# A change to a kernel

A Trainium2 kernel in raw Bass. Each change is traced through the code before it is run; then its result is given, and at the end why.

## The inputs

From the reference program:

~~~python
D_MODEL = 1024
BATCH = 1
SEQ = 512
DEPTH = 2
EPS = 1e-6
NEG_INF = -1e30
FORCED_SCORE = 1e9
NSA_HEADS = 8
NSA_KV_GROUPS = 2
NSA_HEAD_DIM = 64
CMP_BLOCK = 32
CMP_STRIDE = 16
CMP_HIDDEN = 256
SEL_BLOCK = 64
SEL_TOP_N = 16
WINDOW = 512
NSA_Q_BLOCK = 64
MLA_HEADS = 8
MLA_Q_RANK = 256
MLA_KV_RANK = 128
MLA_NOPE_DIM = 64
MLA_ROPE_DIM = 32
MLA_V_DIM = 64
ROPE_THETA = 10000.0
ATTN_Q_BLOCK = 128
REL_BUCKETS = 32
REL_MAX_DIST = 128
CONV_WIDTH = 3
D_FF = 2816
N_EXPERTS = 8
TOP_K = 2
D_FF_EXPERT = 1408
MOE_ROW_BLOCK = 256
NSA_Q_W = NSA_HEADS * NSA_HEAD_DIM
NSA_KV_W = NSA_KV_GROUPS * NSA_HEAD_DIM
NSA_GATE_W = NSA_HEADS * 3
EVEN_IN_SIZES = (NSA_Q_W,) + (NSA_KV_W,) * 6 + (NSA_GATE_W, MLA_Q_RANK, MLA_KV_RANK, MLA_ROPE_DIM)
EVEN_IN_W = sum(EVEN_IN_SIZES)
MIX_OUT_W = NSA_HEADS * NSA_HEAD_DIM + MLA_HEADS * MLA_V_DIM
DEPTH_2 = 1
CHUNK = 64
D_MIX = D_MODEL
LRU_WIDTH = D_MIX // 4
LRU_HEADS = 4
LRU_HEAD_DIM = LRU_WIDTH // LRU_HEADS
CONV_WIDTH_2 = 4
def setup_inputs(seed=0):
    out = dict(first_inputs(seed))
    for name, value in second_inputs(seed + 1).items():
        if name != "x":
            out[name + "_2"] = value
    return out
def setup_inputs(seed=0):
    import zlib
    import numpy as np
    out = dict(_drawn_inputs(seed))
    spreads = {}
    factors = {'nsa_q_norm': 6.854,
     'nsa_k_norm': 3.498,
     'mla_cq_norm': 3.376,
     'mla_ckv_norm': 3.224,
     'mla_q_norm': 4.216,
     'mla_k_norm': 4.639,
     'moe_b_router': 2.858,
     'norm1_g_2': 3.114,
     'lru_ba_2': 64.0,
     'lru_bx_2': 22.343,
     'lru_norm_g_2': 15.873,
     'fox_qnorm_g_2': 7.646,
     'fox_knorm_g_2': 7.891,
     'fox_norm_g_2': 14.781,
     'rwkv_w2_2': 8.0,
     'rwkv_a0_2': 5.802,
     'rwkv_kk_2': 145.45,
     'rwkv_ka_2': 6.065,
     'rwkv_ln_g_2': 33.444,
     'rwkv_ln_b_2': 35.089,
     'norm2_g_2': 3.843,
     'router_gb_2': 36.051,
     'router_eb_2': 37.465,
     'conv_b_2': 2.739}
    for name, (base, spread) in spreads.items():
        noise = np.random.default_rng([zlib.crc32(name.encode()), seed]).standard_normal(out[name].shape)
        drawn = base * np.exp(spread * noise) if base else spread * noise
        out[name] = jnp.asarray(drawn.astype(out[name].dtype))
    for name, factor in factors.items():
        out[name] = (out[name] * factor).astype(out[name].dtype)
    return out
~~~

## The kernel

This version passes the check below. Parts that the changes do not touch are left out, as marked.

~~~python
import math
from contextlib import ExitStack, contextmanager
import numpy as np
import concourse.bass as bass
from concourse import mybir
F32 = mybir.dt.float32
F32R = mybir.dt.float32r
ALU = mybir.AluOpType
ACT = mybir.ActivationFunctionType
AX = mybir.AxisListType
P = 128
SEQ, DM = 512, 1024
NT = SEQ // P
# ... lines 14 to 30 left out
def bcast(ap, shape):
    return ap.to_broadcast(shape)
# ... lines 33 to 35 left out
def stay_busy(nc, C, n, bank=7):
    for _ in range(n):
        nc.tensor.matmul(C.PS[:, bank, 0:P], C.ident[:, :], C.ones[:, :], start=True, stop=True)
def norm_transpose(nc, C, x, gain, xnT, xs, name, loads=None, gain_loaded=None, clear=None, ahead=None):
    with ExitStack() as mem, stage(nc, name, "squared_a squared_v mean root rstd scaled turned placed") as (block, s):
        ss = mem.enter_context(nc.sbuf_tensor(name + "_ss", [P, 4, NT], F32))
        PS = C.PS
# ... lines 43 to 88 left out
def norm_route(nc, C, name, x, xs, xnT, gain, w, bias, score, n, loads, loaded, rows_kept, kept, constants):
    with ExitStack() as mem, stage(nc, name, "squared_a squared_v mean root rstd scaled turned placed_a placed_v logit kept by_token made") as (block, s):
        ss = mem.enter_context(nc.sbuf_tensor(name + "_ss", [P, 4, NT], F32))
        lg = mem.enter_context(nc.sbuf_tensor(name + "_lg", [n, SEQ], F32))
        PS = C.PS
# ... lines 94 to 117 left out
        def _(dve):
            for t in (2, 3):
                nc.vector.tensor_tensor_reduce(out=xnT[:, 2 * t:2 * t + 2].rearrange("p a b -> p (a b)"), in0=x[:, t], in1=x[:, t],
                                               scale=1.0, scalar=0.0, op0=ALU.mult, op1=ALU.add,
                                               accum_out=ss[:, 0, t:t + 1]).then_inc(s["squared_v"], 1)
# ... lines 123 to 142 left out
        def _(pe):
            def turn(t):
                pe.wait_ge(s["scaled"], t + 1)
                if t >= 3:
                    pe.wait_ge(s["placed_a"], t - 2)
                for k in range(KD):
                    ins = nc.tensor.transpose(PS[:, 2 * (t % 3) + k // 4, (k % 4) * P:(k % 4 + 1) * P],
                                              xs[:, t].rearrange("p (m k) -> p k m", k=KD)[:, k], C.ident[:, :])
                ins.then_inc(s["turned"], 1)
# ... lines 152 to 171 left out
def products(nc, C, name, jobs, ready=None, chained=False, loads=None):
    with stage(nc, name, "made taken steps") as (block, s):
        PS = C.PS
# ... lines 175 to 199 left out
def norm_features(nc, C, name, groups, eps=EPS):
# ... lines 201 to 203 left out
    with ExitStack() as mem, stage(nc, name, "squared summed logged rstd steps normed") as (block, s):
        sq = mem.enter_context(nc.sbuf_tensor(name + "_sq", [P, 4, SEQ], F32))
        rs = mem.enter_context(nc.sbuf_tensor(name + "_rs", [P, 2 * B, SEQ], F32))
        tt = mem.enter_context(nc.sbuf_tensor(name + "_tt", [P, 2, SEQ], F32))
        ec = mem.enter_context(nc.sbuf_tensor(name + "_eps", [P, 1], F32))
        PS = C.PS
        first = [0]
# ... lines 211 to 227 left out
        def _(act):
            act.wait_ge(s["squared"], 1)
            for batch in batches:
                for g in batch:
# ... lines 232 to 235 left out
                    nc.scalar.activation(rs[rows, g % (2 * B), 0:n], PS[rows, g % 8, 0:n], ACT.Ln,
                                         bias=ec[rows, 0:1], scale=1.0 / groups[g]["n"]).then_inc(s["logged"], 1)
                for g in batch:
                    rows, n = part(groups[g]["src"][0])
                    act.wait_ge(s["logged"], g + 1)
                    nc.scalar.activation(rs[rows, g % (2 * B), 0:n], rs[rows, g % (2 * B), 0:n], ACT.Exp,
                                         scale=-0.5).then_inc(s["rstd"], 1)
# ... lines 243 to 254 left out
        def _(dve):
# ... lines 256 to 270 left out
            for a in range(0, G, 2):
# ... lines 272 to 274 left out
                for g in gs:
                    rows, n = part(groups[g]["src"][0])
                    for src, gain, dst in zip(groups[g]["src"], groups[g]["gain"], groups[g]["dst"]):
# ... lines 278 to 298 stand in the diff
                loads(sp, s) if beside else loads(sp)
        if beside:
            @block.gpsimd
            def _(pool):
                beside.pool(pool, s)
# ... lines 304 to 452 stand in the diff
    (lh, ll), (rh, rl) = left, right
    nc.tensor.matmul(out, lh, rl, start=start, stop=False)
    nc.tensor.matmul(out, ll, rh, start=False, stop=False)
# ... lines 456 to 458 left out
    return nc.alloc_sbuf_tensor_at(name, shape, F32R, offset=nc.sbuf_base - size)
def f32(ap):
    return ap.bitcast(F32)
def load_projection(sp, w, source, come, ks):
    for k in ks:
        sp.dma_start(w[k], source[:, k]).then_inc(come[k], 16)
def add_projection(nc, C, name, yT, yL, w, wL, x, source, come, early):
    with ExitStack() as mem, stage(nc, name, "y_high w_high y_split w_split made") as (block, s):
        yH = mem.enter_context(nc.sbuf_tensor(name + "_yH", [P, KD, SEQ], F32R))
        wH = mem.enter_context(nc.sbuf_tensor(name + "_wH", [P, KD, DM], F32R))
        PS = C.PS
        outs = [(t, h) for t in range(NT) for h in range(2)]
        @block.sync
        def _(sp):
            load_projection(sp, w, source, come, range(early, KD))
        @block.scalar
        def _(act):
            for k in range(KD):
                nc.scalar.activation(yH[:, k], yT[:, k], ACT.Copy).then_inc(s["y_high"], 1)
# ... lines 478 to 503 left out
def split_features(nc, C, name, xnT, xL, xH, jobs, plain=(), chained=False, loads=None, wH=None):
# ... lines 505 to 509 left out
        PS = C.PS
# ... lines 511 to 580 left out
def gated_parts(nc, C, name, xnT, x, parts, F, wg, wu, wd):
# ... lines 582 to 589 left out
    with ExitStack() as mem:
        def sb(n, shape, dt=F32R):
            return mem.enter_context(nc.sbuf_tensor(name + n, shape, dt))
# ... lines 593 to 600 left out
        PS = C.PS
# ... lines 602 to 745 left out
        def sb(n, shape, dt=F32):
# ... lines 747 to 757 left out
        self.before, self.qi, self.slot, self.token = sb("_before", [P, P]), sb("_qi", [P, 16]), sb("_slot", [P, self.CAP]), mem.enter_context(self.nc.sbuf_tensor(name + "_token", [P, NT, 2], F32R))
        self.numbers = sb("_numbers", [P, NT, 2])
        self.full, self.index, self.low = sb("_full", [P, self.NE, 4]), sb("_index", [P, NT, n]), sb("_lowest", [P, NT, n])
# ... lines 761 to 777 left out
def plan_passes(nc, C, name, tiles, hits, token_rows, kept, pick, weigh, exps, busy, weights=None, token_weights=None, ring=None):
# ... lines 779 to 784 left out
        le, tf, place = sb("_le", [P, Q, NE], m2), sb("_tf", [P, Q], m2), sb("_place", [P, NT, NE], m2)
        own, at = sb("_own", [P, NC, NT, NE], m2), sb("_at", [P, NC, NT], m2)
# ... lines 787 to 791 left out
        PS = C.PS
# ... lines 793 to 937 left out
        self.R, self.AHEAD, self.CUT = 6, 2, 2 if NW else 1
# ... lines 939 to 953 left out
        flat, come = self.w[:, i % self.R, 0:self.size(i)], self.loaded[i % self.R]
# ... lines 955 to 970 left out
def sorted_passes(nc, C, name, x, xnT, ring, tiles, Q, NE, F, NW, OVER, V, least, weights, store_tile=None):
    table, dests, ids, x_come = tiles.table, tiles.dests, tiles.ids, tiles.x_come
    NF, HK, chunks, items = ring.NF, ring.HK, ring.chunks, ring.items
    R, AHEAD, CUT, size, w = ring.R, ring.AHEAD, ring.CUT, ring.size, ring.w
# ... lines 975 to 985 left out
    NI, S = len(items), 3 if OVER else 4
    after = lambda offset, last=NI - 1: {min(4 * c + offset, last): c for c in range(NC)}
# ... lines 988 to 1001 left out
        def sb(n, shape, dt=F32R):
# ... lines 1003 to 1020 left out
        PS, used = C.PS, s["used"]
# ... lines 1022 to 1047 left out
            def store(q, over):
                pool.wait_ge(s["o_act"], before(over)(q, NA, 1) + (NA if over else 1) + NA)
                pool.sem_inc(s["issued"], 1)
                pool.dma_start(go[q, 0:P], O[:, :]).then_inc(s["stored"], 16)
                for j in range(G if over else 0):
                    pool.dma_start(go[q, P:CAP, j * DM // G:(j + 1) * DM // G], Oo[j * OVER:(j + 1) * OVER, :]).then_inc(s["stored"], 16)
                pool.wait_ge(s["stored"], before(over)(q, 16 * NO, 16) + 16 * (NO if over else 1))
                pool.sem_inc(s["o_free"], 1)
# ... lines 1056 to 1130 left out
            pe.sem_inc(s["used"], S)
# ... lines 1132 to 1139 left out
                def turn(c):
                    f, width = chunks[c]
                    pe.wait_ge(s["hid"], q * NC + c + 1)
                    if c >= 2:
                        pe.wait_ge(s["hT_done"], q * NC + c - 1)
                    if over and c >= 1:
                        pe.wait_ge(s["hTo_done"], q * NC + c)
                    for i in range(width // P):
                        ins = nc.tensor.transpose(PS[:, 4 + c % 2, i * P:(i + 1) * P], h[:, c % 2, i * P:(i + 1) * P], C.ident[:, :])
                    ins.then_inc(s["turned"], 1)
                    if over:
                        pe.wait_ge(s["hid_over"], q * NC + c + 1)
                        if c >= 1:
                            pe.wait_ge(s["hT_done"], q * NC + c)
                        nc.tensor.transpose(PS[:, 4 + (c + 1) % 2, 0:P], ho[:, c % 2], C.ident[:, :]).then_inc(s["turned_over"], 1)
# ... lines 1155 to 1257 left out
                def place(c):
                    f, width = chunks[c]
                    act.wait_ge(s["turned"], q * NC + c + 1)
                    nc.scalar.activation(hTH[:, f // P:(f + width) // P].rearrange("p a b -> p (a b)"), PS[:, 4 + c % 2, 0:width],
                                         ACT.Copy).then_inc(s["hT_high"], 1)
# ... lines 1263 to 1428 left out
    C = Consts()
    C.PS = mem.enter_context(nc.psum_tensor("PS", [P, 8, 512], F32))
    C.ident = mem.enter_context(nc.sbuf_tensor("ident", [P, P], F32))
    C.ones = mem.enter_context(nc.sbuf_tensor("ones", [P, P], F32))
    C.ones64 = mem.enter_context(nc.sbuf_tensor("ones64", [P, P], F32))
    C.causal = mem.enter_context(nc.sbuf_tensor("causal", [P, P], F32))
    C.one = mem.enter_context(nc.sbuf_tensor("one", [P, 1], F32))
    C.root_of_one = mem.enter_context(nc.sbuf_tensor("root_of_one", [P, 1], F32))
    C.gains = mem.enter_context(nc.sbuf_tensor("gains", [P, 3, KD], F32))
    C.gains_come = nc.alloc_semaphore("gains_come")
# ... lines 1439 to 1443 left out
NH, HD = 8, 64
# ... lines 1445 to 1448 left out
MQK, ROT = 96, 32
# ... lines 1450 to 1464 left out
    half = ROT // 2
    inv = (np.float32(10000.0) ** (-np.arange(half, dtype=np.float32) / np.float32(half))).astype(np.float32)
# ... lines 1467 to 1470 left out
    turn = np.zeros((ROT, 2, P), np.float32)
# ... lines 1472 to 1484 left out
    rows = np.zeros((P, 9, 14), np.float32)
# ... lines 1486 to 1520 left out
def mixer_even(nc, C, D, x, xnT):
    with ExitStack() as mem:
        def sb(name, shape, m=mem):
            return m.enter_context(nc.sbuf_tensor("ev_" + name, shape, F32))
        yT = sb("yT", [P, 8, SEQ])
        yL = low_alias(nc, "ev_yT_low", [P, 8, SEQ])
        front = sb("front", [P, 4, DM])
# ... lines 1528 to 1530 left out
        vsw = front[:, 3].rearrange("p (t a n) -> p t a n", t=NT, a=2)
        come = [nc.alloc_semaphore(f"ev_wout{k}") for k in range(KD)]
        gate = sb("gate", [P, NT, 3 * NH])
        cq6 = sb("latent", [P, 4, SEQ])
        cq, ckv, kr = cq6[:, 0:2], cq6[:, 2], cq6[:, 3]
        vblk = sb("vblk", [P, 2, 4, HD])
        pcT = sb("pcT", [P, 2, SEQ])
        row_spread = low_alias(nc, "ev_row_spread", [P, 8, P])
        T = sb("T", [P, NH, 2 * P])
# ... lines 1540 to 1548 left out
            X = sb("X", [P, 2, 16, 2, 32], memB)
            w1, w2, pos = sb("w1", [P, 2, 16, 256], memB), sb("w2", [P, 2, 2, P], memB), sb("pos", [P, 2, 16], memB)
            hid, kcT = sb("hid", [P, 2, 2, 64], memB), sb("kcT", [P, 64], memB)
            pair, hid4 = sb("pair", [P, 2, P], memB), sb("hid4", [P, 2, 2, 4, 32], memB)
# ... lines 1553 to 1711 left out
        cosT, sinT, turn = sb("cos", [P, SEQ]), sb("sin", [P, SEQ]), sb("turn", [P, 2, P])
# ... lines 1713 to 1716 left out
        qz = xnT
        def fill(sp):
            for dst, src in ((cosT[:, :], D["rope_table"][0]), (sinT[:, :], D["rope_table"][1]),
                             (turn[64:96], D["rope_spread"].rearrange("p (a n) -> p a n", a=2)),
# ... lines 1721 to 1724 left out
            for k in range(2):
                src = D["mla_w_uq"][0, k * P:(k + 1) * P].rearrange("p (j e c) -> p e j c", e=2, c=MQK)
                sp.dma_start(uq[:, k, 0:SEQ].rearrange("p (h d) -> p h d", d=HD),
                             D["mla_w_uq"][0, k * P:(k + 1) * P].rearrange("p (h c) -> p h c", c=MQK)[:, :, 0:HD]).then_inc(loaded["mla"], 16)
                for e in range(2):
                    rope, turned = (uq[:, k, a + e * P:a + (e + 1) * P].rearrange("p (j d) -> p j d", d=ROT) for a in (SEQ, SEQ + 2 * P))
                    sp.dma_start(rope, src[:, e, :, HD:MQK]).then_inc(loaded["mla"], 16)
                    sp.dma_start(turned[:, :, 0:half], src[:, e, :, HD + half:MQK]).then_inc(loaded["mla"], 16)
                    sp.dma_start(turned[:, :, half:ROT], src[:, e, :, HD:HD + half]).then_inc(loaded["mla"], 16)
            for i in range(2):
                sp.dma_start(ukv[:, i * SEQ:(i + 1) * SEQ].rearrange("p (h d) -> p h d", d=HD),
                             D["mla_w_ukv"][0].rearrange("p (h c) -> p h c", c=P)[:, :, i * HD:(i + 1) * HD]).then_inc(loaded["mla"], 16)
            for slots in C.slots.values():
                sp.dma_start(slots.rearrange("(p a) o -> p (a o)", p=P), none[:, 0:slots.shape[0] // P]).then_inc(loaded["zero"], 16)
# ... lines 1739 to 1766 stand in the diff
                       [t[:, k] for t in (frontL, backL) for k in range(4)], x, wout, come, 4)
        nc.clear_and_free_semaphores(list(loaded.values()) + come)
        nc.all_engine_barrier(sem_only=True)
def norms_and_hidden(nc, C, groups, kc, vc, X, pos, pair, w1, hid, hid4, gate, gq, gm, flip, flip32, loaded, small, load_table, row_sum, row_whole, row_spread):
    srcs = [src for grp in groups for src in grp["src"]]
    high, low = slice(0, FSUMS), slice(LOW, FSUMS)
    by_act = range(0, len(srcs), 2)
    with ExitStack() as mem, stage(nc, "ev_hidden", "ready spread spread_high X_taken eps squared_a squared_p summed logged rstd steps roots rooted normed hid_made gelu sigmoid made") as (block, s):
        sq = mem.enter_context(nc.sbuf_tensor("ev_hidden_sq", [P, len(srcs), SEQ], F32))
        rs = mem.enter_context(nc.sbuf_tensor("ev_hidden_rs", [FSUMS, SEQ], F32))
        tt = mem.enter_context(nc.sbuf_tensor("ev_hidden_tt", [FSUMS, SEQ], F32))
        both = mem.enter_context(nc.sbuf_tensor("ev_hidden_both", [P, SEQ], F32R))
        ec = mem.enter_context(nc.sbuf_tensor("ev_hidden_eps", [P, 1], F32))
        PS = C.PS
        hids = [(v, a) for v in range(2) for a in range(2)]
        done = [0]
        for grp in groups:
            done.append(done[-1] + len(grp["src"]))
# ... lines 1785 to 1901 left out
def compressed_scores(nc, C, q, qz, kc_gain, kcT, hid, hid4, w2, vblk, T, Tr, TcT, flip, flip32, gate, pcT, none, loaded):
    with ExitStack() as mem, stage(nc, "ev_compressed", "keys keys_taken squared summed logged rstd steps normed turned_table values table_taken values_taken "
# ... lines 1904 to 1906 left out
        st, sc = sb("st", [P, 2, SEQ]), sb("sc", [P, 2, NT, 4, 32])
        sq, rs, tt, ec, m = sb("sq", [P, 64]), sb("rs", [P, 64]), sb("tt", [P, 64]), sb("ec", [P, 1]), sb("m", [P, 3, 32])
        PS = C.PS
        rows = sc[:, :, :, :, :].rearrange("p g t h c -> p (g t h) c")
# ... lines 1911 to 2017 left out
        qa, qb, ka, kb = sb("qa", [P, 2, SEQ]), sb("qb", [P, 2, SEQ]), sb("ka", [P, SEQ]), sb("kb", [P, SEQ])
        qo, ko = sb("qo", [P, 2, SEQ]), sb("ko", [P, 2, SEQ])
        rs, tt, ec = sb("rs", [SUMS, 2, SEQ]), sb("tt", [SUMS, 2, SEQ]), sb("ec", [P, 1])
        both = mem.enter_context(nc.sbuf_tensor("lh_both", [P, 2, SEQ], F32R))
        high, low = slice(0, SUMS), slice(LOW, SUMS)
        PS = C.PS
# ... lines 2024 to 2211 left out
        def sb(name, shape, m=mem):
            return m.enter_context(nc.sbuf_tensor("od_" + name, shape, F32))
        yT = sb("yT", [P, 8, SEQ])
        yL = low_alias(nc, "od_yT_low", [P, 8, SEQ])
        taps = sb("taps", [P, TAPS, 8])
        front = sb("front", [P, 4, DM])
        frontL = low_alias(nc, "od_front_low", [P, 4, DM])
        come = [nc.alloc_semaphore(f"od_wout{k}") for k in range(KD)]
        wout = D["od_w_out"][0].rearrange("(k p) n -> p k n", p=P)
# ... lines 2221 to 2255 left out
        jobs = []
# ... lines 2257 to 2263 left out
        back = sb("wout", [P, 4, DM])
# ... lines 2265 to 2281 left out
        def sb(name, shape, m=mem):
# ... lines 2283 to 2286 left out
        one, two, pair = sb("one", [P, NT, NE]), sb("two", [P, NT, NE]), sb("pair", [P, 5, NT])
# ... lines 2288 to 2327 left out
        def sb(name, shape, m=mem):
# ... lines 2329 to 2345 left out
            pair = sb("pair", [P, 5, NT], front)
# ... lines 2347 to 2391 left out
    xL, PS = C.xL, C.PS
# ... lines 2393 to 2404 left out
        def sb(n, shape, dt=F32):
# ... lines 2406 to 2409 left out
        sq, rs, tt, ec = sb("sq", [P, 4, SEQ]), sb("rs", [P, 4, SEQ]), xa[:, :, 0:SEQ], sb("eps", [P, 1])
# ... lines 2411 to 2685 left out
def mixer_second(nc, C, D, x, xnT):
    with ExitStack() as mem:
        def sb(name, shape, m=mem):
            return m.enter_context(nc.sbuf_tensor("s_" + name, shape, F32))
        yT = sb("yT", [P, 8, SEQ])
        yL = low_alias(nc, "s_yT_low", [P, 8, SEQ])
        pm = sb("pm", [P, 7, SEQ + 1])
        cols = {}
# ... lines 2694 to 2698 left out
        low = sb("low", [P, 3, RW])
# ... lines 2700 to 2704 left out
        fq, fk, fk_even, fv = (fox[:, 2 * i:2 * i + 2].rearrange("p a (b n) -> p (a b) n", n=SEQ) for i in range(4))
        fq_even, decay = sb("fq_even", [P, 4, SEQ], memF), sb("decay", [8, SEQ], memF)
        come = [nc.alloc_semaphore(f"s_wout{k}") for k in range(KD)]
        wout = D["w_out_2"][0].rearrange("(k p) n -> p k n", p=P)
# ... lines 2709 to 2725 left out
        with ExitStack() as memW:
# ... lines 2727 to 2740 left out
            norm_transpose(nc, C, x, C.gains[:, 2], xnT, yT[:, :, :].rearrange("p (t a) b -> p t (a b)", a=2), "s_norm",
                           first_pieces, (C.gains_come, 48), clear)
            second_inputs(nc, C, D, xnT, yL, win, W, WL, wfl, loaded, pieces, small, smalls, cols, taps, wa, wx, xa, ga,
                          fq, fq_even, fk, fk_even, fv, fl, pm, yT, decay)
        At, Bt, Kt, Rt, al, gl, bonus, rs, eLx, enL, eL = (
            memF.enter_context(nc.sbuf_tensor("rw_" + n, [P, 2, SEQ], F32)) for n in
            ("At", "Bt", "Kt", "Rt", "al", "gl", "bonus", "rs", "eLx", "enL", "eL"))
        masks, ocol, ec = sb("rw_masks", [P, 6, P], memF), sb("rw_ocol", [P, 2], memF), sb("rw_eps", [P, 1], memF)
        with ExitStack() as m:
# ... lines 2750 to 2762 stand in the diff
        memF.close()
        nc.clear_and_free_semaphores(list(loaded.values()) + come)
        nc.all_engine_barrier(sem_only=True)
class ThirdBranch:
    sems = "shifted mixed kk first_low gates opened summed_low glc rooted cum past grown unit scaled_b affine keyed bonused bonus_sum bonus_done steps_d steps_a steps_p squared normsum nlog nroot"
    def __init__(self, nc, C, pm, cols, low, yT, At, Bt, Kt, Rt, al, gl, bonus, rs, eLx, enL, eL, restart, ocol, ec, shift, loaded):
        self.nc, self.C, self.pm, self.p, self.cols, self.low = nc, C, pm, pm[:, :, 1:], cols, low
        self.yT = yT
        self.At, self.Bt, self.Kt, self.Rt, self.al, self.gl, self.bonus, self.rs = At, Bt, Kt, Rt, al, gl, bonus, rs
# ... lines 2772 to 2775 left out
    def sync(self, sp, s, masks, D):
        sp.dma_start(masks[:, :, :], D["wkv_masks"].rearrange("m p c -> p m c")).then_inc(self.loaded, 16)
        sp.dma_start(self.restart[:, :], D["chunk_restart"]).then_inc(self.loaded, 16)
    def pool(self, pool, s):
        g, p, flat = self.nc.gpsimd, self.p, self.flat
        def done(ins, name, n):
# ... lines 2782 to 2784 left out
        done(g.tensor_tensor(flat(self.bonus), flat(self.At), flat(self.At), ALU.mult), "kk", 3)
        pool.wait_ge(s["cum"], 2)
        done(g.tensor_tensor(flat(self.eLx), flat(self.eL), flat(self.enL), ALU.subtract), "past", 1)
        pool.wait_ge(s["unit"], 1)
        done(g.tensor_tensor(flat(self.Bt), flat(self.At), flat(self.al), ALU.mult), "scaled_b", 1)
        pool.wait_ge(s["affine"], 2)
        done(g.tensor_tensor(self.al[:, :, :], self.al[:, :, :], p[:, 2:4], ALU.mult), "keyed", 1)
# ... lines 2792 to 2795 left out
        for m in range(4):
            pool.wait_ge(s["stored"], m + 1)
# ... lines 2798 to 2801 left out
            g.tensor_tensor(self.squares[m], self.yT[:, 2 + m], self.yT[:, 2 + m], ALU.mult).then_inc(s["squared"], 1)
    def tensor(self, pe, s, u):
        t, PS, p, low, C = self.nc.tensor, self.C.PS, self.p, self.low, self.C
        if u == 0:
# ... lines 2806 to 2821 stand in the diff
            i = (u - 23) // 3
            pe.wait_ge(s["bonused"], i + 1)
# ... lines 2824 to 2830 stand in the diff
                ins = t.matmul(PS[:, 7, :], C.ones[:, :], self.squares[m], start=m == 0, stop=False)
            ins.then_inc(s["normsum"], 1)
    def tensor_end(self, pe, s):
# ... lines 2834 to 2837 left out
    def scalar(self, act, s, u):
        a, PS, flat, cols = self.nc.scalar, self.C.PS, self.flat, self.cols
        if u == 1:
            for n, (bank, dst, i, b) in enumerate(((5, self.enL, 0, "w0"), (6, self.enL, 1, "w0"), (7, self.al, 0, "a0"), (4, self.al, 1, "a0"))):
                act.wait_ge(s["first_low"], n + 1)
                a.activation(dst[:, i], PS[:, bank, :], ACT.Sigmoid, bias=cols[b][:, i:i + 1]).then_inc(s["gates"], 1)
# ... lines 2844 to 2850 stand in the diff
        if u == 11:
            a.activation(flat(self.enL), flat(self.eL), ACT.Exp, scale=-1.0).then_inc(s["grown"], 1)
        if u == 13:
            act.wait_ge(s["grown"], 2)
            a.activation(flat(self.eL), flat(self.eL), ACT.Exp).then_inc(s["grown"], 1)
    def scalar_end(self, act, s):
        act.wait_ge(s["normsum"], 2)
        act.wait_ge(s["unit"], 1)
        self.nc.scalar.activation(self.rs[:, 0], self.C.PS[:, 7, :], ACT.Ln, bias=self.ec[:, 0:1], scale=1.0 / FW).then_inc(s["nlog"], 1)
        act.wait_ge(s["nlog"], 1)
        self.nc.scalar.activation(self.rs[:, 0], self.rs[:, 0], ACT.Exp, scale=-0.5).then_inc(s["nroot"], 1)
    def vector(self, dve, s, u):
        v, PS, flat, cols, p = self.nc.vector, self.C.PS, self.flat, self.cols, self.p
        At, al, bonus = self.At, self.al, self.bonus
# ... lines 2865 to 2876 left out
        if u == 3:
            dve.wait_ge(s["gates"], 2)
            v.tensor_scalar(flat(self.enL), flat(self.enL), -math.exp(-0.5), None, ALU.mult).then_inc(s["steps_d"], 1)
# ... lines 2880 to 2886 stand in the diff
            v.tensor_tensor_scan(self.eL[:, u - 5], self.restart[:, :], self.enL[:, u - 5], 0.0, ALU.mult, ALU.add).then_inc(s["cum"], 1)
        if u == 9:
            dve.wait_ge(s["rooted"], 2)
            v.tensor_scalar(flat(self.rs), flat(self.rs), 1e-12, None, ALU.max).then_inc(s["steps_d"], 1)
        if u in (10, 11, 12, 13):
            dve.wait_ge(s["steps_d"], 3)
            part = self.rs[:, (u - 10) // 2, (u - 10) % 2 * 256:(u - 10) % 2 * 256 + 256]
            v.reciprocal(part, part).then_inc(s["steps_d"], 1)
# ... lines 2895 to 2923 left out
def rwkv(nc, C, D, yT, xnT, pm, cols, prep, spare, At, Bt, Kt, Rt, al, gl, bonus, eLx, enL, eL, masks):
    PR, HH = 2, 4
    with ExitStack() as mem:
        def sb(name, shape, m=mem):
            return m.enter_context(nc.sbuf_tensor("rw_" + name, shape, F32))
        p = pm[:, :, 1:]
        with ExitStack() as m:
# ... lines 2931 to 2941 left out
            S = sb("S", [P, 9, PR, HD], m)
# ... lines 2943 to 2957 left out
            def placed(T, t):
# ... lines 2959 to 2962 left out
            def job(by, need, items, take):
# ... lines 2964 to 2972 left out
            def turned(by, need, parts, take):
# ... lines 2974 to 3153 left out
        def sb(n, shape, dt=F32):
# ... lines 3155 to 3157 left out
        PS = C.PS
# ... lines 3159 to 3266 left out
    stored = nc.alloc_semaphore("out_stored")
    with ExitStack() as mem:
        x = mem.enter_context(nc.sbuf_tensor("x", [P, NT, DM], F32))
        xnT = mem.enter_context(nc.sbuf_tensor("xnT", [P, KD, SEQ], F32))
        xL = low_alias(nc, "xnT_low", [P, KD, SEQ])
        C = make_consts(nc, mem)
        C.xL = xL
        def dram(name, shape, dt=F32):
            return nc.dram_tensor(name, shape, dt, kind="Internal").ap()
        most = {"moe_pass": 15 * 160 + 32, "hm_pass": 8 * P}
        C.slots = {n: dram(n + "_slots", [a, 1], U32) for n, a in most.items()}
        C.made_rows = {n: dram(n + "_made", [a, DM]) for n, a in most.items()}
# ... lines 3279 to 3304 left out
~~~

## The check

Each version is built for the chip and then run in the instruction-level simulator with its race detector on. The run must end, and the outputs must be finite and agree with the reference within bounds. A version can fail by a data race, a semaphore race, a deadlock, NaN or inf, wrong values, a read of memory that it has not written, or a refusal by the build. The simulator fills memory that was never written with NaN and refuses most reads of bytes that still belong to an earlier tile.

## Change 1, to the kernel above

~~~diff
--- before.py
+++ after.py
@@ -278,21 +278,23 @@
                         nc.vector.scalar_tensor_tensor(out=dst, in0=src, scalar=gain, in1=rs[rows, g % (2 * B), 0:n],
                                                        op0=ALU.mult, op1=ALU.mult).then_inc(s["normed"], 1)
                 dve.wait_ge(s["normed"], first[gs[-1] + 1])
-def attention(nc, C, name, jobs, loads=None, beside=None):
-    U = NT * len(jobs)
-    banks = (0, 1, 2) if beside else (0, 1, 2, 7)
-    R = LAG = len(banks)
-    pairs = len(jobs) // 2
+def attention(nc, C, name, pairs, loads=None, beside=None):
+    U = NT * len(pairs)
+    VALUES = (6,) if beside else (6, 7)
+    VALUED = NT + 2
     with ExitStack() as mem, stage(
             nc, name, "scored biased maxed exped inv coef scaled turned placed valued stored " + (beside.sems if beside else "")) as (block, s):
-        pr = mem.enter_context(nc.sbuf_tensor(name + "_p", [P, R, SEQ], F32))
-        pn = mem.enter_context(nc.sbuf_tensor(name + "_pn", [P, R, SEQ], F32))
-        pT = mem.enter_context(nc.sbuf_tensor(name + "_pT", [P, 4, NT, SEQ], F32))
-        st = mem.enter_context(nc.sbuf_tensor(name + "_st", [P, 4, 8], F32))
+        pr = mem.enter_context(nc.sbuf_tensor(name + "_p", [P, 3, 2, SEQ], F32))
+        pT = mem.enter_context(nc.sbuf_tensor(name + "_pT", [P, 2, 2, NT, SEQ], F32))
+        st = mem.enter_context(nc.sbuf_tensor(name + "_st", [P, 4, 4, 2], F32))
         PS = C.PS
         stores = [0]
-        for m in range(pairs):
-            stores.append(stores[-1] + (1 if jobs[2 * m]["stop"] else 0))
+        for pair in pairs:
+            stores.append(stores[-1] + (1 if pair["stop"] else 0))
+        def width(u):
+            return (u % NT + 1) * P
+        def scores_of(u):
+            return PS[:, u % 2 * 2:u % 2 * 2 + 2]
         if loads is not None:
             @block.sync
             def _(sp):
@@ -304,149 +306,119 @@
         @block.tensor
         def _(pe):
             def scores(u):
-                job, i = jobs[u // NT], u % NT
-                if u >= R:
-                    pe.wait_ge(s["exped"], u - R + 1)
-                q, k = job["q"], job["k"]
-                ins = nc.tensor.matmul(PS[:, banks[u % R], 0:(i + 1) * P], q[:, i * P:(i + 1) * P], k[:, 0:(i + 1) * P],
-                                       start=True, stop=job["extra"] is None)
-                if job["extra"] is not None:
-                    ins = nc.tensor.matmul(PS[:, banks[u % R], 0:(i + 1) * P], job["extra"][0], job["extra"][1][:, 0:(i + 1) * P],
-                                           start=False, stop=True)
+                pair, i = pairs[u // NT], u % NT
+                for n in range(2):
+                    if u >= 2:
+                        pe.wait_ge(s["exped"], 2 * (u - 2) + n + 1)
+                    ins = nc.tensor.matmul(PS[:, u % 2 * 2 + n, 0:width(u)], pair["q"][n][:, i * P:(i + 1) * P],
+                                           pair["k"][n][:, 0:width(u)], start=True, stop=True)
                 ins.then_inc(s["scored"], 1)
             def turn(u):
-                i = u % NT
-                pe.wait_ge(s["scaled"], u + 1)
-                if u >= 2:
-                    pe.wait_ge(s["placed"], u - 1)
-                for kb in range(i + 1):
-                    ins = nc.tensor.transpose(PS[:, 3 + u % 2, kb * P:(kb + 1) * P], pn[:, u % R, kb * P:(kb + 1) * P],
-                                              C.ident[:, :])
+                if u >= 1:
+                    pe.wait_ge(s["placed"], u)
+                for n in range(2):
+                    pe.wait_ge(s["scaled"], 2 * u + n + 1)
+                    for kb in range(u % NT + 1):
+                        ins = nc.tensor.transpose(PS[:, 4 + n, kb * P:(kb + 1) * P], pr[:, u % 3, n, kb * P:(kb + 1) * P],
+                                                  C.ident[:, :])
                 ins.then_inc(s["turned"], 1)
             def values(m, kb):
-                both = jobs[2 * m], jobs[2 * m + 1]
-                bank, start, stop = 5 + both[0]["bank"], both[0]["start"], both[0]["stop"]
+                pair = pairs[m]
+                bank = VALUES[stores[m] % len(VALUES)]
                 if kb == 0:
-                    pe.wait_ge(s["placed"], NT * (2 * m + 2))
-                    if start and stores[m] >= 2:
-                        pe.wait_ge(s["stored"], stores[m] - 1)
-                    if both[0]["first"] is not None:
-                        for job in both:
-                            nc.tensor.matmul(PS[job["rows"], bank, :], job["first"][0], job["first"][1], start=True, stop=False)
-                for n, job in enumerate(both):
-                    ins = nc.tensor.matmul(PS[job["rows"], bank, kb * P:SEQ], job["v"](kb), pT[:, (2 * m + n) % 4, kb, kb * P:SEQ],
-                                           start=kb == 0 and start and job["first"] is None, stop=kb == NT - 1 and stop)
-                    if kb == NT - 1:
-                        ins.then_inc(s["valued"], 1)
-            for u in range(U + LAG + NT):
+                    if pair["start"] and stores[m] >= len(VALUES):
+                        pe.wait_ge(s["stored"], stores[m] - len(VALUES) + 1)
+                    if pair["first"] is not None:
+                        for n in range(2):
+                            nc.tensor.matmul(PS[pair["rows"][n], bank, :], pair["first"][n][0], pair["first"][n][1], start=True, stop=False)
+                    pe.wait_ge(s["placed"], NT * (m + 1))
+                for n in range(2):
+                    ins = nc.tensor.matmul(PS[pair["rows"][n], bank, kb * P:SEQ], pair["v"](kb, n), pT[:, m % 2, n, kb, kb * P:SEQ],
+                                           start=kb == 0 and pair["start"] and pair["first"] is None, stop=kb == NT - 1 and pair["stop"])
+                ins.then_inc(s["valued"], 1)
+            for u in range(U + VALUED):
                 if u < U:
                     scores(u)
-                if 0 <= u - LAG < U:
-                    turn(u - LAG)
-                v = u - LAG - 2 * NT
-                if v >= 0 and v % (2 * NT) < NT:
-                    values(v // (2 * NT), v % (2 * NT))
+                v = u - VALUED
+                if v >= 0:
+                    values(v // NT, v % NT)
+                if 0 <= u - 2 < U:
+                    turn(u - 2)
                 if beside:
-                    beside.tensor(pe, s, u)
+                    beside.tensor(pe, s, 2 * u)
+                    beside.tensor(pe, s, 2 * u + 1)
             if beside:
                 beside.tensor_end(pe, s)
-            pe.wait_ge(s["exped"], U)
+            pe.wait_ge(s["exped"], 2 * U)
             stay_busy(nc, C, 16 if beside else 5, 0)
         @block.scalar
         def _(act):
             def exps(u):
-                i = u % NT
                 act.wait_ge(s["maxed"], u + 1)
-                if u >= R:
-                    act.wait_ge(s["scaled"], u - R + 1)
-                nc.scalar.activation(pr[:, u % R, 0:(i + 1) * P], PS[:, banks[u % R], 0:(i + 1) * P], ACT.Exp,
-                                     bias=st[:, 0, u % 8:u % 8 + 1], accum_out=st[:, 1, u % 8:u % 8 + 1]).then_inc(s["exped"], 1)
-            def scale(u):
-                i = u % NT
-                act.wait_ge(s["coef"], u + 1)
-                if u >= R:
-                    act.wait_ge(s["turned"], u - R + 1)
-                nc.scalar.activation(pn[:, u % R, 0:(i + 1) * P], pr[:, u % R, 0:(i + 1) * P], ACT.Copy,
-                                     scale=st[:, 2, u % 8:u % 8 + 1]).then_inc(s["scaled"], 1)
+                if u >= 3:
+                    act.wait_ge(s["turned"], u - 2)
+                for n in range(2):
+                    nc.scalar.activation(pr[:, u % 3, n, 0:width(u)], PS[:, u % 2 * 2 + n, 0:width(u)], ACT.Exp,
+                                         bias=st[:, 0, u % 4, n:n + 1], accum_out=st[:, 1, u % 4, n:n + 1]).then_inc(s["exped"], 1)
             def place(u):
-                if u % 4 not in (1, 2):
-                    return
-                j, i = u // NT, u % NT
+                m, i = u // NT, u % NT
                 act.wait_ge(s["turned"], u + 1)
-                if u >= 1:
-                    act.wait_ge(s["placed"], u)
-                if j >= 4:
-                    act.wait_ge(s["valued"], (j // 2 - 1) * 2)
-                nc.scalar.activation(pT[:, j % 4, 0:i + 1, i * P:(i + 1) * P],
-                                     PS[:, 3 + u % 2, 0:(i + 1) * P].rearrange("p (k c) -> p k c", c=P), ACT.Copy).then_inc(s["placed"], 1)
-            for u in range(U + LAG + 1):
+                if m >= 2:
+                    act.wait_ge(s["valued"], NT * (m - 2) + i + 1)
+                nc.scalar.activation(pT[:, m % 2, :, 0:i + 1, i * P:(i + 1) * P],
+                                     PS[:, 4:6, 0:width(u)].rearrange("p n (k c) -> p n k c", c=P), ACT.Copy).then_inc(s["placed"], 1)
+            for u in range(U + 1):
                 if u < U:
                     exps(u)
-                if 0 <= u - 1 < U:
-                    scale(u - 1)
-                if 0 <= u - LAG < U:
-                    place(u - LAG)
+                if u >= 1:
+                    place(u - 1)
                 if beside:
-                    beside.scalar(act, s, u)
+                    beside.scalar(act, s, 2 * u)
+                    beside.scalar(act, s, 2 * u + 1)
             if beside:
                 beside.scalar_end(act, s)
         @block.vector
         def _(dve):
-            def biased(u):
-                job, i = jobs[u // NT], u % NT
-                wb = job["bias"].shape[1]
-                w = min(wb, (i + 1) * P)
+            def maxed(u):
+                bias = pairs[u // NT]["bias"]
+                wb = bias.shape[2]
+                w = min(wb, width(u))
                 dve.wait_ge(s["scored"], u + 1)
-                cols = slice((i + 1) * P - w, (i + 1) * P)
-                nc.vector.tensor_tensor(PS[:, banks[u % R], cols], PS[:, banks[u % R], cols], job["bias"][:, wb - w:wb],
-                                        ALU.add).then_inc(s["biased"], 1)
-            def maxed(u):
-                i = u % NT
+                at = scores_of(u)[:, :, width(u) - w:width(u)]
+                nc.vector.tensor_tensor(at, at, bias[:, :, wb - w:wb], ALU.add).then_inc(s["biased"], 1)
                 dve.wait_ge(s["biased"], u + 1)
-                nc.vector.tensor_reduce(st[:, 0, u % 8:u % 8 + 1], PS[:, banks[u % R], 0:(i + 1) * P], AX.X, ALU.max,
-                                        negate=True).then_inc(s["maxed"], 1)
-            def coef(u):
-                job, i = jobs[u // NT], u % NT
-                dve.wait_ge(s["exped"], u + 1)
-                at = slice(u % 8, u % 8 + 1)
-                if job["gate"] is None:
-                    nc.vector.reciprocal(st[:, 2, at], st[:, 1, at]).then_inc(s["coef"], 1)
+                nc.vector.tensor_reduce(st[:, 0, u % 4], scores_of(u)[:, :, 0:width(u)], AX.X, ALU.max, negate=True).then_inc(s["maxed"], 1)
+            def scaled(u):
+                gate = pairs[u // NT]["gate"]
+                dve.wait_ge(s["exped"], 2 * u + 2)
+                if gate is None:
+                    nc.vector.reciprocal(st[:, 2, u % 4], st[:, 1, u % 4]).then_inc(s["coef"], 1)
                 else:
-                    nc.vector.reciprocal(st[:, 3, at], st[:, 1, at]).then_inc(s["inv"], 1)
+                    nc.vector.reciprocal(st[:, 3, u % 4], st[:, 1, u % 4]).then_inc(s["inv"], 1)
                     dve.wait_ge(s["inv"], u + 1)
-                    nc.vector.tensor_tensor(st[:, 2, at], st[:, 3, at], job["gate"](i), ALU.mult).then_inc(s["coef"], 1)
-            def place(u):
-                if u % 4 in (1, 2):
-                    return
-                j, i = u // NT, u % NT
-                dve.wait_ge(s["turned"], u + 1)
-                if u >= 1:
-                    dve.wait_ge(s["placed"], u)
-                if j >= 4:
-                    dve.wait_ge(s["valued"], (j // 2 - 1) * 2)
-                nc.vector.tensor_copy(pT[:, j % 4, 0:i + 1, i * P:(i + 1) * P],
-                                      PS[:, 3 + u % 2, 0:(i + 1) * P].rearrange("p (k c) -> p k c", c=P)).then_inc(s["placed"], 1)
+                    nc.vector.tensor_tensor(st[:, 2, u % 4], st[:, 3, u % 4], gate(u % NT), ALU.mult).then_inc(s["coef"], 1)
+                dve.wait_ge(s["coef"], u + 1)
+                for n in range(2):
+                    nc.vector.tensor_scalar(pr[:, u % 3, n, 0:width(u)], pr[:, u % 3, n, 0:width(u)], st[:, 2, u % 4, n:n + 1], None,
+                                            ALU.mult).then_inc(s["scaled"], 1)
             def store(m):
-                if jobs[2 * m]["stop"]:
-                    dve.wait_ge(s["valued"], 2 * m + 2)
-                    nc.vector.tensor_copy(jobs[2 * m]["out"], PS[:, 5 + jobs[2 * m]["bank"], :]).then_inc(s["stored"], 1)
+                if pairs[m]["stop"]:
+                    dve.wait_ge(s["valued"], NT * (m + 1))
+                    nc.vector.tensor_copy(pairs[m]["out"], PS[:, VALUES[stores[m] % len(VALUES)], :]).then_inc(s["stored"], 1)
             done = 0
-            for u in range(U + LAG + NT + 2):
-                if u < U:
-                    biased(u)
+            for u in range(U + VALUED + 2):
                 if u < U:
                     maxed(u)
                 if 0 <= u - 1 < U:
-                    coef(u - 1)
-                if 0 <= u - LAG < U:
-                    place(u - LAG)
-                v = u - LAG - 3 * NT - 1
-                if v >= 0 and v % (2 * NT) == 0:
-                    store(v // (2 * NT))
+                    scaled(u - 1)
+                v = u - VALUED - NT
+                if v >= 0 and v % NT == 0:
+                    store(v // NT)
                     done += 1
                 if beside:
-                    beside.vector(dve, s, u)
-            assert done == pairs
+                    beside.vector(dve, s, 2 * u)
+                    beside.vector(dve, s, 2 * u + 1)
+            assert done == len(pairs)
             if beside:
                 beside.vector_end(dve, s)
 def split_product(nc, out, left, right, start, stop):
@@ -1739,28 +1711,30 @@
             for rows in C.made_rows.values():
                 for a in range(0, rows.shape[0], P):
                     sp.dma_start(rows[a:a + P], zero).then_inc(loaded["zero"], 16)
-        jobs = []
+        gates = gate[:, :, :].rearrange("p t (h b) -> p t h b", b=3)
+        pairs = []
         for m in range(NH // 2):
             for br, k in enumerate((ks, kw)):
-                for h in (2 * m, 2 * m + 1):
-                    g, half = h // 4, slice(h // 4 * HD, (h // 4 + 1) * HD)
-                    jobs.append(dict(q=qz[:, h], k=k[:, :], v=lambda kb, br=br, half=half: vsw[:, kb, br, half],
-                                     bias=T[:, h], extra=None, gate=lambda i, h=h, br=br: gate[:, i, 3 * h + 1 + br:3 * h + 2 + br],
-                                     first=(vblk[:, g, h % 4], pcT[:, g]) if br == 0 else None, start=br == 0, stop=br == 1,
-                                     rows=slice(h % 2 * HD, (h % 2 + 1) * HD), bank=m % 2, out=yT[:, m]))
-        attention(nc, C, "ev_nsa", jobs, fill)
+                duo, g = (2 * m, 2 * m + 1), 2 * m // 4
+                half = slice(g * HD, (g + 1) * HD)
+                pairs.append(dict(q=[qz[:, h] for h in duo], k=[k[:, :]] * 2, v=lambda kb, n, br=br, half=half: vsw[:, kb, br, half],
+                                  bias=T[:, 2 * m:2 * m + 2], gate=lambda i, m=m, br=br: gates[:, i, 2 * m:2 * m + 2, 1 + br],
+                                  first=[(vblk[:, g, h % 4], pcT[:, g]) for h in duo] if br == 0 else None, start=br == 0, stop=br == 1,
+                                  rows=[slice(n * HD, (n + 1) * HD) for n in range(2)], out=yT[:, m]))
+        attention(nc, C, "ev_nsa", pairs, fill)
         with ExitStack() as m3:
             km, vm = sb("km", [P, NH, SEQ], m3), sb("vm", [P, NT, 512], m3)
             filled = 16 * sum(1 + rows.shape[0] // P for rows in C.made_rows.values())
             latent_heads(nc, C, cq, ckv, kr, uq, ukv, gm, cosT, sinT, turn, pick, spread, heads, xnT, km, vm, loaded, filled)
-            jobs = []
-            for h in range(NH):
-                used = slice(0, MQK if h % 2 == 0 else P)
-                jobs.append(dict(q=xnT[used, h], k=km[used, h], v=lambda kb, h=h: vm[:, kb, h * HD:(h + 1) * HD],
-                                 bias=C.causal[:, :], extra=None, gate=None, first=None, start=True, stop=True,
-                                 rows=slice(h % 2 * HD, (h % 2 + 1) * HD), bank=h // 2 % 2, out=yT[:, 4 + h // 2]))
+            causal = bcast(C.causal[:, :].unsqueeze(1), [P, 2, P])
+            used = (slice(0, MQK), slice(0, P))
+            pairs = []
+            for m in range(NH // 2):
+                pairs.append(dict(q=[xnT[used[n], 2 * m + n] for n in range(2)], k=[km[used[n], 2 * m + n] for n in range(2)],
+                                  v=lambda kb, n, m=m: vm[:, kb, (2 * m + n) * HD:(2 * m + n + 1) * HD], bias=causal, gate=None, first=None,
+                                  start=True, stop=True, rows=[slice(n * HD, (n + 1) * HD) for n in range(2)], out=yT[:, 4 + m]))
             wout = D["ev_w_out"][0].rearrange("(k p) n -> p k n", p=P)
-            attention(nc, C, "ev_mla", jobs, lambda sp: load_projection(sp, [front[:, k] for k in range(4)], wout, come, range(4)))
+            attention(nc, C, "ev_mla", pairs, lambda sp: load_projection(sp, [front[:, k] for k in range(4)], wout, come, range(4)))
         back = sb("wout", [P, 4, DM])
         backL = low_alias(nc, "ev_wout_low", [P, 4, DM])
         add_projection(nc, C, "ev_out", yT, yL, [t[:, k] for t in (front, back) for k in range(4)],
@@ -2750,13 +2724,13 @@
             restart, shift = sb("restart", [P, SEQ], m), sb("shift", [P, SEQ], m)
             prep = ThirdBranch(nc, C, pm, cols, low, yT, At, Bt, Kt, Rt, al, gl, bonus, rs, eLx, enL, eL, restart, ocol, ec, shift,
                                loaded["wkv"])
-            jobs = []
-            for h in range(8):
-                half = slice(h % 2 * HD, h % 2 * HD + HD)
-                jobs.append(dict(q=(fq_even, fq)[h % 2][:, h // 2], k=(fk_even, fk)[h % 2][:, h // 2], v=lambda kb, h=h: fv[:, kb, h * HD:(h + 1) * HD],
-                                 bias=C.causal[:, :], extra=None, gate=None, first=None, start=True, stop=True,
-                                 rows=half, bank=h // 2 % 2, out=yT[:, 2 + h // 2]))
-            attention(nc, C, "s_fox", jobs, lambda sp, s: prep.sync(sp, s, masks, D), prep)
+            causal = bcast(C.causal[:, :].unsqueeze(1), [P, 2, P])
+            pairs = []
+            for m in range(4):
+                pairs.append(dict(q=[fq_even[:, m], fq[:, m]], k=[fk_even[:, m], fk[:, m]],
+                                  v=lambda kb, n, m=m: fv[:, kb, (2 * m + n) * HD:(2 * m + n + 1) * HD], bias=causal, gate=None, first=None,
+                                  start=True, stop=True, rows=[slice(n * HD, (n + 1) * HD) for n in range(2)], out=yT[:, 2 + m]))
+            attention(nc, C, "s_fox", pairs, lambda sp, s: prep.sync(sp, s, masks, D), prep)
         spare = [t.rearrange("p t (h c) -> p t h c", h=4) for t in (fq, fk, fk_even, fv)]
         rwkv(nc, C, D, yT, xnT, pm, cols, prep, spare, At, Bt, Kt, Rt, al, gl, bonus, eLx, enL, eL, masks)
         end_and_project(nc, C, yT, yL, wouts, woutsL, x, wout, come, At, Bt, Kt, Rt, eL, bonus, gl, cols)
@@ -2806,16 +2780,16 @@
             for bank, i, part, rows in ((5, 0, 0, slice(0, 32)), (6, 1, 0, slice(0, 32)), (7, 0, 1, slice(32, 64)), (4, 1, 1, slice(32, 64))):
                 t.matmul(PS[:, bank, :], low[rows, part, i * P:(i + 1) * P], p[rows, 6], start=True, stop=True).then_inc(s["first_low"], 1)
         if u == 2:
-            pe.wait_ge(s["gates"], 2)
+            pe.wait_ge(s["gates"], 3)
             for i in range(2):
-                t.matmul(PS[:, 5 + i, :], low[HD:P, 2, i * P:(i + 1) * P], p[HD:P, 6], start=True, stop=True).then_inc(s["opened"], 1)
+                t.matmul(PS[:, 6 + i, :], low[HD:P, 2, i * P:(i + 1) * P], p[HD:P, 6], start=True, stop=True).then_inc(s["opened"], 1)
         if u == 3:
             pe.wait_ge(s["gates"], 4)
         if u == 6:
             pe.wait_ge(s["glc"], 2)
             pe.wait_ge(s["kk"], 3)
             for i in range(2):
-                t.matmul(PS[:, 5 + i, :], C.ones64[:, :], self.bonus[:, i], start=True, stop=True).then_inc(s["summed_low"], 1)
+                t.matmul(PS[:, 6 + i, :], C.ones64[:, :], self.bonus[:, i], start=True, stop=True).then_inc(s["summed_low"], 1)
         if u == 10:
             pe.wait_ge(s["rooted"], 2)
         if u in (23, 26):
@@ -2824,7 +2798,7 @@
             if i:
                 pe.wait_ge(s["bonus_done"], 1)
             t.matmul(PS[:, 7, :], C.ones64[:, :], self.bonus[:, i], start=True, stop=True).then_inc(s["bonus_sum"], 1)
-        if u == 30:
+        if u == 37:
             pe.wait_ge(s["bonus_done"], 2)
             for m in range(2):
                 pe.wait_ge(s["squared"], m + 1)
@@ -2844,7 +2818,7 @@
         if u == 7:
             for i in range(2):
                 act.wait_ge(s["summed_low"], i + 1)
-                a.activation(self.rs[:, i], PS[:, 5 + i, :], ACT.Sqrt).then_inc(s["rooted"], 1)
+                a.activation(self.rs[:, i], PS[:, 6 + i, :], ACT.Sqrt).then_inc(s["rooted"], 1)
         if u == 9:
             act.wait_ge(s["past"], 1)
             a.activation(flat(self.eLx), flat(self.eLx), ACT.Exp).then_inc(s["grown"], 1)
@@ -2880,7 +2854,7 @@
         if u == 4:
             for i in range(2):
                 dve.wait_ge(s["opened"], i + 1)
-                v.tensor_copy(self.gl[:, i], PS[:, 5 + i, :]).then_inc(s["glc"], 1)
+                v.tensor_copy(self.gl[:, i], PS[:, 6 + i, :]).then_inc(s["glc"], 1)
         if u in (5, 6):
             dve.wait_ge(s["steps_d"], 2)
             dve.wait_ge(self.loaded, 32)
~~~

### Trace

1. The hunks, in order.
- `attention` head: `jobs` becomes `pairs`; U = 4·len(pairs). Score banks become 0-3 in two pairs, transposes use banks 4 and 5, values use bank 6 (and 7 without `beside`). `pn` goes; `pr` is [P,3,2,512], `pT` [P,2,2,4,512], `st` [P,4,4,2].
- Tensor block: `scores`, `turn`, `values`, order within a trip, two `beside` steps per trip.
- Scalar block: `exps` writes two halves, `scale` goes, `place` does every unit.
- Vector block: paired bias and max, `scaled` in place, `store`.
- Callers: `ev_nsa` 8 pairs, `ev_mla` 4, `s_fox` 4 with `prep`.
- `ThirdBranch`: `opened`, `summed_low` and their readers move to banks 6 and 7; the gates wait goes 2 to 3; the norm sum moves from u 30 to 37.

2. Space. `pr` is 12288 bytes per partition and `pT` 32768. Before, `pr`+`pn` were 16384 (12288 with `beside`) and `pT` 32768. `st` stays at 128. There is no growth.

3. Score banks. `scores(2)` writes bank 0 after exped ≥ 1 and bank 1 after exped ≥ 2. `exps(0)` follows maxed ≥ 1, so the vector accesses to both banks are finished too. At u=15, banks 2 and 3 wait for exped 27 and 28, which `exps(13)` gives. Can the single `scored` increment on n=1 miss n=0? The Trainium skill's TensorE page says MATMULs complete in program order, so the increment covers both.

4. Slots of `pr`. `exps(3)` writes slot 0 after turned ≥ 1, thus after `turn(0)` has read it; `turn(0)` waited for scaled 1 and 2. At u=15, turned ≥ 13 covers `turn(12)`, also slot 0. The vector multiply waits for exped ≥ 2u+2 and coef ≥ u+1. The removed `scaled` wait on the scalar engine is implied by `turned`.

5. `st` has four slots. Could `coef(4)` overwrite a scalar that `scaled(0)` still reads? It waits for exped 10; `exps(4)` follows turned ≥ 2, and `turn(0)` waited for scaled 2. `accum_out` of `exps(4)` is behind the same chain, since coef(0) was awaited before scaling. For `maxed(4)` writing row 0, trip 3 already waited for exped 6, past `exps(0)`. `inv(4)` is behind exped 10 as well. Every reuse is closed.

6. Transposes and `pT`. `turn(u)` waits for placed ≥ u, so banks 4 and 5 are free. `place` of pair m, block i writes kb 0..i at column block i of slot m%2. Readers of those blocks in pair m-2 are kb ≤ i, and the wait is valued ≥ 4(m-2)+i+1, one increment per kb. For m=2, i=0 that is 1; for m=3, i=3 it is 8. Exact. `values(m,0)` waits for placed ≥ 4(m+1), and the later kb follow it.

7. Value banks. In `ev_nsa`, `stores` runs 0,0,1,1,2,2,3,3,4, so pairs 0 and 1 share bank 6, pairs 2 and 3 bank 7, and pair 4 waits for stored 1. The `first` matmuls start rows 0:64 and 64:128, which are separate quadrants, so one start does not clear the other's bits. Moving them before the `placed` wait is harmless: they read `vblk` and `pcT` only, and the `stored` wait is still ahead. With `beside`, pair m waits for stored ≥ m before restarting bank 6.

8. Is there a cycle on `stored`? For m=1 PE stands at trip 10, having issued `scores(10)`. DVE trip 10 needs scored 11 and exped 20. `exps(9)` needs turned 7, long done; ACT reaches it after `place(7)`, needing `turn(7)` of PE trip 9. Then `store(0)` needs valued 4 from PE trip 9. No link returns to PE trip 10. Pairs 2 and 3 repeat this at trips 14 and 18.

9. Start and tail. ACT trip 1 `place(0)` needs `turn(0)` in PE trip 2, needing scaled 2 from DVE trip 1 and exped 2 for `scores(2)`; both come earlier. PE runs trips 0..21 and `values(3,3)` falls at 21. DVE runs 0..23 and `store(3)` falls at 22. ACT runs 0..16 and `place(15)` falls at 16. `done` reaches 4 (8 for nsa: U=32, last store at 38 of 0..39). `stay_busy` on bank 0 waits for exped 2U.

10. `ThirdBranch` banks. u=0 writes 5,6,7,4, read by ACT in that order. u=2 rewrites 6 and 7 after gates 3, which covers 5,6,7. Banks 4 and 5 are first needed by `turn(0)` in trip 2, after gates 4 awaited at u=3, trip 1. u=6 rewrites 6 and 7 after glc 2. u=10, trip 5, waits for rooted 2, and `values(0,0)` first touches bank 6 in trip 6. The readers `gl` and `rs` use 6+i too.

11. `ThirdBranch` cycles. u=6 on PE (trip 3) needs glc 2 from DVE u=4 (trip 2), needing opened 2 from PE trip 1. ACT u=7 (trip 3) sits behind `place(2)`, needing `turn(2)` in PE trip 4; PE reaches it because rooted is awaited only in trip 5. DVE u=9 (trip 4) waits for rooted 2, while `turn(2)` needs only scaled 6 from DVE trip 3. ACT u=9 needs `past`, after cum 2 from DVE u=6, trip 3.

12. The bonus sums at u=23 and 26 are in PE trips 11 and 13 on bank 7, unused by values here. u=37 is trip 18; squared 2 needs stored 2, from DVE trip 14. The old u=30 would be trip 15. `tensor_end` follows trip 21, and stored 4 comes at DVE trip 22, needing valued 16 from trip 21. The vector steps past u=13 and part of the pool code are left out; their range grew from 41 to 48 steps, so none that existed is dropped. Scalar steps end at u=13.

13. Operands. `st[:,0,u%4]` is [P,2] for a reduction of [P,2,w] along X. The bias add has one PSUM tensor input. `gates[:, i, 2m:2m+2, 1+br]` picks columns 3h+1+br, as before. `T[:, 2m:2m+2]` has shape[2]=256; `causal` is [P,2,128] with a zero step. `place` has three free dimensions on both sides with equal shapes. fp32 writes to PSUM are legal. The `v` lambdas bind m, br and half as defaults; q and k match the old parity choice.

14. Nothing printed fails. The riskiest new access is the value matmul on bank 6 beside the branch, closed by `pe.wait_ge(s["rooted"], 2)` at u=10 and by the `stored` wait. What remains is the unprinted vector and pool steps under the doubled pace. The forecast is that it passes.

Verdict before the run: it passes the check (chance of passing: 85 in 100).

### Result

The version passed the check. It also gave the right result on a Trainium2 chip.

## Why change 1 passed

A near version failed with a data race:

~~~text
PsumBankConflict: PSUM bank conflict (core 0): PE WRITE(PS) and the earlier Activation READ(PS) both use PSUM bank 7, partitions 0-31, and nothing orders them: the earlier instruction is Activation instruction #727 and engine PE is only synchronized with Activation instructions through #726.
Prior Instruction I-12668 : ACT Activation wait:S[s_fox_first_low]>=3 out=[dt.float32@rw_al_set:[[1024, 128], [1, 512]]] in=[dt.float32@PS_set+3584:[[4096, 128], [1, 512]], dt.float32@s_a0_set:[[2, 128], [1, 1]], 1, 0] func=ActivationFunctionType.Sigmoid  update:S[s_fox_gates]++1
[cut]
~~~

From that version to this one:

~~~diff
--- before.py
+++ after.py
@@ -2781,5 +2781,5 @@
                 t.matmul(PS[:, bank, :], low[rows, part, i * P:(i + 1) * P], p[rows, 6], start=True, stop=True).then_inc(s["first_low"], 1)
         if u == 2:
-            pe.wait_ge(s["gates"], 2)
+            pe.wait_ge(s["gates"], 3)
             for i in range(2):
                 t.matmul(PS[:, 6 + i, :], low[HD:P, 2, i * P:(i + 1) * P], p[HD:P, 6], start=True, stop=True).then_inc(s["opened"], 1)
~~~

The easiest place to break was the second use of bank 7 by the branch beside `s_fox`. At u=0 PE fills banks 5, 6, 7 and 4, and ACT reads them in that order, one `gates` increment each. At u=2 the old code rewrote `PS[:, 5 + i, :]`, banks 5 and 6, so `gates` 2 was enough. The change moves this to `PS[:, 6 + i, :]`, banks 6 and 7, and bank 7 is the third read. `pe.wait_ge(s["gates"], 3)` orders it before the matmul.

The near version kept 2. Its message fits exactly: the earlier ACT instruction waits `first_low` >= 3, reads `PS_set+3584` (3584 / 512 = bank 7) and is #727, while PE is synchronized only through #726, the second read. The PE write is unnamed; it is likely the u=2, i=1 matmul.

The deciding rule is in the message and the PSUM page: two engines on one bank and quadrant must be ordered. The page says a collision raises an error, with wrong reads. In the kernel before the change, banks 5 and 6 kept u=2 off bank 7. The near version on a chip: not run.

The trace in hindsight. The forecast was right. Step 10 decided it: gates 3 "covers 5,6,7", which matches the read order 5, 6, 7, 4. Step 14 ranked the later value matmul on bank 6 as riskiest; the near version shows bank 7 at u=2 was an equally thin place. Recounted and correct: `values(1,0)` at trip 10, the last `store` at 22 of 0..23, and 41 against 48 vector steps. Step 12 rested on left-out vector and pool lines, and `tensor_end` is left out as well. The pass settles the doubt about those lines for this check, and the chip run gave the right result.

To carry over. When a change moves a matmul's output to another PSUM bank, recount the semaphore value it waits for against the order in which the other engine reads the banks, since a count that covered the old banks may stop one short.
